# A change to a kernel

A Trainium2 kernel in Tile. Each change is traced through the code before it is run; then its result is given, and at the end why.

## The inputs

From the reference program:

~~~python
D_MODEL = 1024
BATCH = 1
SEQ = 256
DEPTH = 2
DEC_BATCH = 8
DEC_SEQ = 1
PAST_LEN = 256
PAGE_SIZE = 128
N_A_LAYERS = DEPTH // 2
N_B_LAYERS = DEPTH - N_A_LAYERS
S5_GROUP = 16
S5_GROUPS = D_MODEL // S5_GROUP
S5_STATE = 64
DT_MIN = 1e-3
DT_MAX = 1e-1
D_FF = 4 * D_MODEL
HEAD_DIM = 64
N_Q_HEADS = D_MODEL // HEAD_DIM
N_KV_HEADS = 4
Q_PER_KV = N_Q_HEADS // N_KV_HEADS
N_BRANCH = 3
CMP_BLOCK = 32
SEL_BLOCK = 64
N_SEL = 16
WINDOW = 512
CMP_HIDDEN = 4 * HEAD_DIM
Q_BLOCK = 64
ROPE_THETA = 10000.0
RMS_EPS = 1e-6
FORCE_SCORE = 1e3
kernel_name = 's5_nsa_yoco_decoder_step'
~~~

The reference program's inputs, by name, type and shape:

~~~text
x_prompt: float32 [1, 256, 1024]
x_sample: float32 [8, 1, 1024]
cache_cmp_kv: float32 [20, 128, 2, 4, 64]
cache_slc_kv: float32 [20, 128, 2, 4, 64]
cache_win_kv: float32 [8, 256, 2, 4, 64]
state_s5: float32 [1, 8, 64, 64, 2]
page_table: int32 [8, 2]
norm_mix: float32 [2, 1024]
norm_mlp: float32 [2, 1024]
w_up: float32 [2, 1024, 4096]
w_down: float32 [2, 4096, 1024]
s5_a_re: float32 [1, 64, 64]
s5_a_im: float32 [1, 64, 64]
s5_log_dt: float32 [1, 64]
s5_b_re: float32 [1, 64, 64, 16]
s5_b_im: float32 [1, 64, 64, 16]
s5_c_re: float32 [1, 64, 16, 64]
s5_c_im: float32 [1, 64, 16, 64]
s5_d: float32 [1, 1024]
s5_w_glu: float32 [1, 1024, 2048]
kv_norm: float32 [1024]
w_kv: float32 [1024, 1536]
k_norm: float32 [3, 64]
cmp_pos: float32 [2, 32, 64]
cmp_w1: float32 [2, 2048, 256]
cmp_w2: float32 [2, 256, 64]
nsa_w_in: float32 [1, 1024, 1072]
q_norm: float32 [1, 64]
nsa_w_o: float32 [1, 1024, 1024]
~~~

## The kernel

This version passes the check below. Parts that the changes do not touch are left out, as marked.

~~~python
import math
from contextlib import ExitStack
import numpy as np
import concourse.bass as bass
import concourse.tile as tile
from concourse import mybir
from concourse.masks import make_identity
NEG = -1e30
def _rope_tab(pos):
    f = np.power(np.float32(10000.0), -np.arange(32, dtype=np.float32) / np.float32(32)).astype(np.float32)
    a = np.asarray(pos, np.float32)[:, None] * f[None]
    c, s = np.cos(a), np.sin(a)
    return np.concatenate([c, c], 1), np.concatenate([-s, s], 1)
def shape_constants():
    p = np.arange(128)
    d = {}
    d["mask4"] = (p[:, None] // 32 == np.arange(4)[None]) * 1.0
    d["tri"] = np.where(p[None, :] <= p[:, None], 0.0, NEG)
    d["bone"] = (p[:, None] // 64 == p[None, :] // 64) / 64.0
    rot = np.zeros((128, 128))
    for m in range(128):
        if m % 64 < 32:
# ... lines 23 to 30 left out
    d["cs256"] = np.stack([np.tile(c[0], 2), np.tile(np.abs(s[0]) * np.sign(s[0][63] if s[0][63] else 1), 2)], 1)
    d["cs256"][:, 1] = np.tile(np.concatenate([s[0][32:], s[0][32:]]), 2)
# ... lines 33 to 58 left out
def small_constants():
    p = np.arange(128)
    t = p % 64 // 16
    return np.concatenate([t[:, None] == t[None], p[:, None] == 16 * np.arange(4)[None],
                           p[:, None] % 16 == np.arange(16)[None],
                           (p // 16 % 2)[:, None] == np.arange(2)[None]], 1).astype(np.float32)
# ... lines 65 to 67 left out
AF = mybir.ActivationFunctionType
ALU = mybir.AluOpType
AX = mybir.AxisListType
PSUM = bass.MemoryType.PSUM
PI = math.pi
EPS = 1e-6
NT = 264
class Ctx:
    pass
def mult(eng, out, a, b):
    eng.tensor_tensor(out, a, b, ALU.mult)
EXPC = (0.4999999403953552, 0.16666419804096222, 0.04166772961616516, 0.008374846540391445, 0.0013859227765351534)
def exp_acc(nc, pool, out, x, shape):
    V = nc.vector
    t, k, r, q = (pool.tile(shape, F32, tag=f"ex{i}", name=f"ex{i}") for i in range(4))
    s2 = pool.tile(shape, I32, tag="ex4", name="ex4")
# ... lines 84 to 93 left out
def rsqrt_steps(nc, pool, out, v, shape, bufs=None):
    V = nc.vector
    y = pool.tile(shape, F32, tag="rs0", name="rs0", bufs=bufs)
    a = pool.tile(shape, F32, tag="rs1", name="rs1", bufs=bufs)
    s = pool.tile(shape, I32, tag="rs2", name="rs2", bufs=bufs)
# ... lines 99 to 109 left out
def rsqrt_bits(nc, pool, out, v, shape, bufs=None):
    for _ in rsqrt_steps(nc, pool, out, v, shape, bufs):
        pass
def together(a, b, nb=1):
    for _ in a:
        for _ in range(nb):
            next(b, None)
    for _ in b:
        pass
F = dict(n=2, o=7, q=4, r=5)
def s5_stage(K, filler):
    nc, A, O = K.nc, K.A, K.O
    ident, ps = K.ident, K.ps
    V, S, G = nc.vector, nc.scalar, nc.gpsimd
    p, sm, tp = K.s5p, K.s5s, K.s5t
    TT = V.tensor_tensor
    def e8(shape, name, dt=F32):
        return K.e8.tile(shape, dt, tag="e8", name=name)
    tl = sm.tile([128, 1], F32, name="tl")
    S.activation(tl, K.ones[:, 0:1], AF.Sin)
    al = sm.tile([128, 3, 32], F32, name="al")
    nc.sync.dma_start(al, A["s5_al"])
    K.ptab = sm.tile([1, 16], I32, name="ptab")
    nc.sync.dma_start(K.ptab, A["page_table"])
    Bl = p.tile([128, 2, 2, 16, 16], F32, name="Bl")
    gB = p.tile([128, 2, 16, 16], F32, name="gB")
    nc.scalar.dma_start(Bl, A["s5_b"])
    nc.scalar.dma_start(gB, A["s5_gain"])
    K.fs = fs = e8([128, 2336], "fs")
# ... lines 139 to 141 left out
    Cl = p.tile([128, 2, 2, 16, 16], F32, name="Cl")
    nc.scalar.dma_start(Cl, A["s5_c"])
    U = e8([128, 2, 8, 2, 73], "U")
# ... lines 145 to 153 left out
    Bb = p.tile([128, 2, 16, 32], F32, name="Bb")
    V.memset(Bb, 0.0)
    Fb = p.tile([128, 4, 2, 16, 32], F32, name="Fb")
    def zero(t, n):
        S.activation(t, K.ones[:, 0:1].to_broadcast([128, n]), AF.Copy, scale=0.0)
# ... lines 159 to 162 left out
    dt = sm.tile([128, 32], F32, name="dt")
    exp_acc(nc, sm, dt, al[:, 2], [128, 32])
    ad = sm.tile([128, 2, 32], F32, name="ad")
    TT(ad, al[:, 0:2], dt.unsqueeze(1).to_broadcast([128, 2, 32]), ALU.mult)
    ard, aid = ad[:, 0], ad[:, 1]
    kf = sm.tile([128, 32], F32, name="kf")
    MAGIC = 12582912.0
    V.tensor_scalar(kf, aid, 1.0 / (2 * PI), MAGIC, ALU.mult, ALU.add)
    V.tensor_scalar(kf, kf, MAGIC, None, ALU.subtract)
    rs = sm.tile([128, 2, 32], F32, name="rs")
# ... lines 173 to 179 left out
    PIF = 3.1415925
    V.tensor_scalar(r, r, PIF, -PIF, ALU.min, ALU.max)
    sc = sm.tile([128, 2, 32], F32, name="sc")
# ... lines 183 to 185 left out
    mag = sm.tile([128, 32], F32, name="mag")
    exp_acc(nc, sm, mag, ard, [128, 32])
    den = sm.tile([128, 32], F32, name="den")
    t0 = sm.tile([128, 32], F32, name="t0")
    t1 = sm.tile([128, 32], F32, name="t1")
    am1 = sm.tile([128, 32], F32, name="am1")
# ... lines 192 to 195 left out
    def table(n, name):
        return tuple(sm.tile([128, n, 2, 2, 16], F32, name=f"{name}{i}") for i in "xrq")
    def swapped(x):
        return x[:, :, :, ::-1]
    def as_mult(T, a, b, act=False):
        x, r_, q_ = (t[:, a:b].rearrange("p k h r s -> p (k h) r s") for t in T)
        n = 2 * (b - a)
        re = x[:, :, 0:1].to_broadcast([128, n, 2, 16])
        if act:
            S.activation(r_, re, AF.Copy)
            S.activation(q_[:, :, 0], x[:, :, 1], AF.Copy, scale=-1.0)
            S.activation(q_[:, :, 1], x[:, :, 1], AF.Copy)
        else:
            V.tensor_copy(r_, re)
            V.tensor_scalar(q_[:, :, 0], x[:, :, 1], -1.0, None, ALU.mult)
            V.tensor_copy(q_[:, :, 1], x[:, :, 1])
    def tmul(T, o, a, y, n):
        x, r_, q_ = T
        w = sm.tile([128, n, 2, 2, 16], F32, tag="tw", name="tw")
        TT(x[:, o:o + n], x[:, a:a + n], r_[:, y:y + 1].to_broadcast([128, n, 2, 2, 16]), ALU.mult)
        TT(w, swapped(x)[:, a:a + n], q_[:, y:y + 1].to_broadcast([128, n, 2, 2, 16]), ALU.mult)
        TT(x[:, o:o + n], x[:, o:o + n], w, ALU.add)
    PT = PX, PR, PQ = table(5, "p")
# ... lines 219 to 223 left out
    t2 = sm.tile([128, 32], F32, name="t2")
# ... lines 225 to 231 left out
    ZR = sm.tile([128, 2, 2, 16], F32, name="ZR")
    ZQ = sm.tile([128, 2, 2, 16], F32, name="ZQ")
# ... lines 234 to 246 left out
    CQ = sm.tile([128, 4, 2, 2, 16], F32, name="CQ")
# ... lines 248 to 252 left out
    def gain(h):
        TT(Bl[:, h], Bl[:, h], gB[:, h].unsqueeze(1).to_broadcast([128, 2, 16, 16]), ALU.mult)
    def big(shape):
        n = int(np.prod(shape[1:]))
        return tp.tile([128, 2048], F32, tag="big", name="big")[:, 0:n]
    def powers_in(h):
        E[h] = e8([128, 2, 16, 4, 16], f"E{h}")
        e3[h] = p.tile([128, 2, 16, 16], F32, tag="e3", name="e3")
# ... lines 261 to 272 left out
    def bbar_block(h):
        for b in range(2):
            hs = slice(64 * b, 64 * b + 64)
            S.activation(Bb[hs, :, :, 16 * b:16 * b + 16], e3[h][hs], AF.Copy)
    def transpose_in(h):
        ET[h] = e8([128, 8, 2, 128], f"ET{h}")
        ETf = ET[h].rearrange("p q r x -> p (q r) x")
        for i in range(0, 16, 4):
            pt = ps("tr")
            for j in range(4):
                q, ri = (i + j) // 2, (i + j) % 2
                nc.tensor.transpose(pt[:, 128 * j:128 * j + 128],
                                    E[h][:, ri, 2 * q:2 * q + 2].rearrange("p a t c -> p (a t c)"), ident)
            S.activation(ETf[:, i:i + 4], pt[:, 0:512].rearrange("p (n x) -> p n x", x=128), AF.Copy)
    St = K.e16.tile([128, 2, 32, 73], F32, tag="e16", name="St")
# ... lines 288 to 308 left out
    def powers_out(h):
        Fc[h] = e8([128, 4, 2, 16, 16], f"Fc{h}")
        sh = [128, 4, 2, 16, 16]
        kb = lambda x: x[:, 1:5, h].unsqueeze(4).to_broadcast(sh)
        TT(Fc[h], Cl[:, h].unsqueeze(1).to_broadcast(sh), kb(PR), ALU.mult)
        w = big(sh).rearrange("p (k r s c) -> p k r s c", k=4, r=2, c=16)
        TT(w, Cl[:, h, ::-1].unsqueeze(1).to_broadcast(sh), kb(PQ), ALU.mult)
        TT(Fc[h], Fc[h], w, ALU.add)
    def expand(h, a, n):
        for b in range(2):
            hs = slice(64 * b, 64 * b + 64)
            S.activation(Fb[hs, :, :, a:a + n, 16 * b:16 * b + 16].rearrange("p k r s c -> p (k r) s c"),
                         Fc[h][hs, :, :, a:a + n].rearrange("p k r s c -> p (k r) s c"), AF.Copy)
    Kb = [None, None]
    dgn = sm.tile([128, 8], F32, name="dgn")
    dsk = sm.tile([128, 8, 16], F32, name="dsk")
# ... lines 325 to 345 left out
    SX = sm.tile([128, 9, 3, 32], F32, name="sx")
    def scan_tables():
        hs2 = lambda t: t.rearrange("p (h s) -> p h s", h=2)
        V.tensor_copy(hs2(SX[:, 1, 1]), PX[:, 4, :, 0])
        V.tensor_copy(hs2(SX[:, 1, 2]), PQ[:, 4, :, 0])
        V.tensor_copy(hs2(SX[:, 1, 0]), PX[:, 4, :, 1])
        for o, n in ((2, 1), (3, 2), (5, 4)):
            x, y = SX[:, o:o + n, 1:3], o - 1
            w = sm.tile([128, 4, 2, 32], F32, tag="tw", name="sw")[:, 0:n]
            TT(x, SX[:, 1:1 + n, 1:3], SX[:, y:y + 1, 1:2].to_broadcast([128, n, 2, 32]), ALU.mult)
            TT(w, SX[:, 1:1 + n, 2:0:-1], SX[:, y:y + 1, 0:3:2].to_broadcast([128, n, 2, 32]), ALU.mult)
            TT(x, x, w, ALU.add)
            V.tensor_scalar(SX[:, o:o + n, 0], SX[:, o:o + n, 2], -1.0, None, ALU.mult)
    def step(dst, src, n, i):
        sh = [128, 2, 32, n]
        w = tp.tile([128, 2048], F32, tag="big", name="big")
        a, b_ = (w[:, 512 * i:512 * i + 512].rearrange("p (r s n) -> p r s n", r=2, n=8)[:, :, :, 0:n] for i in range(2))
        x, o = St[:, :, :, src:src + n], St[:, :, :, dst:dst + n]
        TT(a, x, SX[:, i, 1:2].to_broadcast([128, 2, 32]).unsqueeze(3).to_broadcast(sh), ALU.mult)
        TT(b_, x[:, ::-1], SX[:, i, 0:3:2].unsqueeze(3).to_broadcast(sh), ALU.mult)
        TT(o, o, a, ALU.add)
        TT(o, o, b_, ALU.add)
    def up():
        for i in range(1, 7):
            step(16 + 8 * i, 8 + 8 * i, 8, 1)
        step(9, 64, 7, 1)
    def carry():
        for s in range(1, 7):
            step(9 + s, 8 + s, 1, 8)
    def down(s0, n):
        sl = slice(s0, s0 + n)
        for r_ in (0, 1):
            for rev in (0, 1):
                w = big([128, n, 7, 7]).rearrange("p (s i x) -> p s i x", i=7, x=7)
                c = St[:, r_ ^ rev, sl, 9:16].unsqueeze(2).to_broadcast([128, n, 7, 7])
                m = SX[:, 1:8, 2 * r_ if rev else 1, sl].rearrange("p i s -> p s i").unsqueeze(3).to_broadcast([128, n, 7, 7])
                o = St[:, r_, sl, 16:72].rearrange("p s (i x) -> p s i x", x=8)[:, :, :, 1:8]
                TT(w, c, m, ALU.mult)
                TT(o, o, w, ALU.add)
    yh, yl = [None], [None]
    def conv(ft, py):
        for d in range(4):
            nc.tensor.matmul(py[:, 8 + 64 * d if d else 0:NT], Kb[ft // 4][:, ft % 4, d],
                             xh[:, ft, 8 if d else 0:NT - 64 * d], start=(d == 0), stop=False)
    def from_states(ft, py):
        for t in range(4):
            for ri in range(2):
                for qd in range(4):
                    sl = 4 * (ft % 4) + qd
                    c0 = 8 if t else 0
                    nc.tensor.matmul(py[32 * qd:32 * qd + 32, c0 + 64 * t:72 + 64 * t], Fb[:, t, ri, sl],
                                     St[:, ri, 16 * (ft // 4) + sl, c0:72], start=False, stop=(t == 3 and ri == 1))
        ge = tp.tile([128, NT], F32, tag="ge", name="ge", bufs=2)
        S.activation(ge, py[:, 0:NT], AF.Gelu_apprx_tanh)
        S.activation(yh[0][:, ft], ge, AF.Copy)
        return ge
# ... lines 402 to 405 left out
    vm = sm.tile([128, 73], F32, name="vm")
    V.tensor_reduce(vm, pm[:, 0:511].rearrange("p (k n) -> p n k", k=7), AX.X, ALU.add)
    V.tensor_scalar(vm, vm, 1.0 / 1024, EPS, ALU.mult, ALU.add)
    rB = sm.tile([128, 73], F32, name="rB")
    rsqrt_bits(nc, sm, rB, vm, [128, 73])
    def scaled(h):
        u = U[:, h].rearrange("p q b n -> p (q b) n")
        TT(u, u, rB.unsqueeze(1).to_broadcast([128, 16, 73]), ALU.mult)
# ... lines 414 to 422 left out
    rb = sm.tile([128, NT], F32, name="rb")
# ... lines 424 to 446 left out
    for ft in range(6):
# ... lines 448 to 450 left out
    for ft in (6, 7):
# ... lines 452 to 454 left out
    def rests(fts):
        for ft in fts:
            TT(yl[0][:, ft], ges[ft], yh[0][:, ft].bitcast(F32), ALU.subtract)
# ... lines 458 to 462 left out
        for ft in range(s0 // 4, (s0 + n) // 4):
# ... lines 464 to 472 left out
    def finals():
# ... lines 474 to 485 left out
        X = fs[:, 1536:1632].rearrange("p (k s) -> p k s", k=3)
# ... lines 487 to 491 left out
        V.tensor_scalar(fin[:, 1], fin[:, 1], -1.0, None, ALU.mult)
        nc.sync.dma_start(O["s5_prompt"], fs[:, 1888:1952])
        yield
    K.finals = finals()
    filler(1000)
    return yh[0], yl[0]
def wload(K, src):
    raw = K.wr.tile([128, 8, 128], F32, tag="raw", name="raw")
    K.nc.sync.dma_start(raw, src)
    return raw
def wsplit(K, raw, n=8, parts=None):
    nc = K.nc
    for c in range(0, n, 4):
        h = K.wh.tile([128, 4, 128], F32R, tag="wh", name="wh")
        l = K.wh.tile([128, 4, 128], F32R, tag="wl", name="wl")
        for cols, src in parts or [(slice(0, 128), raw)]:
            nc.scalar.activation(h[:, :, cols], src[:, c:c + 4], AF.Copy)
            nc.vector.tensor_tensor(l[:, :, cols], src[:, c:c + 4], h[:, :, cols].bitcast(F32), ALU.subtract)
        for k in range(4):
            yield c + k, h[:, k], l[:, k]
def mm3(nc, out, wh, wl, xh, xl, start, stop):
    nc.tensor.matmul(out, wh, xh, start=start, stop=False)
    nc.tensor.matmul(out, wh, xl, start=False, stop=False)
    nc.tensor.matmul(out, wl, xh, start=False, stop=stop)
def split_x(K, src, h, l, g=None):
    nc = K.nc
    if g is None:
        nc.scalar.activation(h, src, AF.Copy)
        nc.vector.tensor_tensor(l, src, h.bitcast(F32), ALU.subtract)
    else:
        nc.scalar.activation(h, src, AF.Copy, scale=g)
        nc.vector.scalar_tensor_tensor(l, src, g, h.bitcast(F32), ALU.mult, ALU.subtract)
class Norm:
    def __init__(self, K):
        self.K = K
        self.acc = K.act.tile([128, NT], F32, tag="nacc", name="nacc")
        self.n = 0
    def add(self, x):
        nc, K = self.K.nc, self.K
        if self.n == 0:
            nc.scalar.activation(self.acc, x, AF.Square)
        else:
            sq = K.tmp.tile([128, NT], F32, tag="t", name="sq")
            nc.scalar.activation(sq, x, AF.Square)
            nc.gpsimd.tensor_tensor(self.acc, self.acc, sq, ALU.add)
        self.n += 1
    def meansq(self):
        nc, K = self.K.nc, self.K
        pt = K.ps("tr")
        nc.tensor.matmul(pt[:, 0:NT], K.ones, self.acc, start=True, stop=True)
        v = K.act.tile([128, NT], F32, tag="nv", name="nv")
        nc.vector.tensor_scalar(v, pt[:, 0:NT], 1.0 / 1024, EPS, ALU.mult, ALU.add)
        return v
def glu(K, gh, gl, xp, x, on_tile):
    nc = K.nc
    wv = K.A["s5_w_glu"]
    for m in range(8):
        pts = []
        for i in (1, 0):
            raw = wload(K, wv[i, m])
            pt = K.ps("mm")
            pts.append(pt)
            for k, h, l in wsplit(K, raw):
                mm3(nc, pt[:, 0:NT], h, l, gh[:, k], gl[:, k], k == 0, k == 7)
            if i == 1:
                sg = K.tmp.tile([128, NT], F32, tag="t", name="sg")
                nc.scalar.activation(sg, pt[:, 0:NT], AF.Sigmoid)
        z = K.tmp.tile([128, NT], F32, tag="t", name="z")
# ... lines 560 to 565 left out
def mlp(K, layer, xh, xl, norm, x, on_tile, side):
    nc = K.nc
    wu, wd = K.A["w_up"][layer], K.A["w_down"][layer]
    hh = [K.hid.tile([128, 8, NT], F32R, tag=f"hh{i}", name=f"hh{i}") for i in range(4)]
    hl = [K.hid.tile([128, 8, NT], F32R, tag=f"hl{i}", name=f"hl{i}") for i in range(4)]
    for m in range(32):
        raw = wload(K, wu[m])
        pt = K.ps("mm")
        for k, h, l in wsplit(K, raw):
            mm3(nc, pt[:, 0:NT], h, l, xh[:, k], xl[:, k], k == 0, k == 7)
        r = K.tmp.tile([128, NT], F32, tag="t", name="r")
        nc.scalar.activation(r, pt[:, 0:NT], AF.Relu)
        a = K.tmp.tile([128, NT], F32, tag="t", name="a")
        nc.vector.tensor_tensor(a, r, r, ALU.mult)
        split_x(K, a, hh[m // 8][:, m % 8], hl[m // 8][:, m % 8])
        if m == 0:
            r2 = norm.meansq()
            nc.vector.reciprocal(r2, r2)
        side(m)
    for m in range(8):
        pt = K.ps("mm")
        for q in range(4):
            raw = wload(K, wd[m, q])
            for k, h, l in wsplit(K, raw):
                mm3(nc, pt[:, 0:NT], h, l, hh[q][:, k], hl[q][:, k],
                    q + k == 0, q == 3 and k == 7)
        z = K.tmp.tile([128, NT], F32, tag="t", name="z")
# ... lines 593 to 595 left out
NP = 'm'
PDP = ()
PDA = ()
CPA = (0,)
PO = 'po'
NEG = -1e30
NPOOL = 20
def e8(K, shape, name, dt=F32):
    return K.e8.tile(shape, dt, tag="e8", name=name)
def comp_loads(K):
    nc = K.nc
    c = K.cp
    K.w2 = c.tile([128, 4, 64], F32, name="w2")
    nc.sync.dma_start(K.w2, K.A["cmp_w2"].rearrange("(x p) e -> p x e", p=128))
    K.gk = c.tile([128, 4, 64], F32, name="gk")
    nc.sync.dma_start(K.gk.rearrange("p a d -> p (a d)"), K.A["gains"].broadcast_to((128, 256)))
def comp_setup(K):
    nc = K.nc
    c = K.cp
    nc.gpsimd.tensor_scalar(K.gk[:, 3], K.gk[:, 3], 0.125, None, ALU.mult)
    K.ccT = c.tile([128, 2, 64], F32, name="ccT")
    rope_tables(K, K.ccT[:, 0], K.ccT[:, 1], K.cst("ccC"), K.cst("ccS"), 0)
    K.bias = c.tile([128, 4], F32, name="cbias")
    K.vcs = c.tile([128, 2, 64], F32, name="vcs")
    K.kcT = c.tile([128, 2, 64], F32, name="kcT")
def rope_tables(K, T1, T2, c, s, gi):
    g = K.gk[:, gi]
    G = K.nc.gpsimd
    G.tensor_tensor(T1, c, g, ALU.mult)
    G.tensor_tensor(T2[:, 0:32], s[:, 0:32], g[:, 32:64], ALU.mult)
    G.tensor_tensor(T2[:, 32:64], s[:, 32:64], g[:, 0:32], ALU.mult)
def comp_norm(K, pool, out, src, n):
    nc, V = K.nc, K.nc.vector
    sq = pool.tile([n, 64], F32, tag="cn", name="csq", bufs=3)
    ss = pool.tile([n, 1], F32, tag="cs1", name="css", bufs=2)
    nc.scalar.activation(sq, src, AF.Square, accum_out=ss)
    V.tensor_scalar(ss, ss, 1.0 / 64, EPS, ALU.mult, ALU.add)
    ri = pool.tile([n, 1], F32, tag="cs1", name="cri", bufs=2)
    rsqrt_bits(nc, pool, ri, ss, [n, 1])
    y = pool.tile([n, 64], F32, tag="cn", name="cy", bufs=3)
    t = pool.tile([n, 64], F32, tag="cn", name="ct", bufs=3)
# ... lines 637 to 641 left out
def sample_compress(K):
    nc = K.nc
    S, V, G = nc.scalar, nc.vector, nc.gpsimd
    K.pages = [nc.sync.value_load(K.ptab[0:1, i:i + 1]) for i in range(16)]
    w1v = K.A["cmp_w1"]
    def load(s, hf):
        blk = K.fil.tile([128, 17, 8, 16], F32, tag="blk", name="blk", bufs=3)
        f = lambda t: t.rearrange("p l x -> p (l x)")
        for pg in range(16):
            nc.sync.dma_start(f(blk[:, pg]), K.A["cache_cmp"][s, hf, bass.ds(K.pages[pg], 1)].rearrange("o p x -> (o p) x"))
        nc.sync.dma_start(f(blk[:, 16]), K.A["cmp_pos"][s, hf])
        return blk
    def load_w(s, lc):
        w = K.wr.tile([128, 4, 256], F32, tag="raw", name="w1")
        nc.sync.dma_start(w, w1v[s][:, 4 * lc:4 * lc + 4])
        return w
    w = {(0, lc): load_w(0, lc) for lc in range(2)}
    blk = {(0, 0): load(0, 0)}
    yield
    blk[0, 1] = load(0, 1)
    for lc in (2, 3):
        w[0, lc] = load_w(0, lc)
    yield
    comp_loads(K)
    blk[1, 0] = load(1, 0)
    yield
    for s in range(2):
        pts = [K.ps("fl"), K.ps("fl")]
        for lc in range(4):
            for l in range(4):
                for hf in range(2):
                    ll = 4 * lc + l
                    nc.tensor.matmul(pts[hf][:, 0:272], w[s, lc][:, l, 128 * hf:128 * hf + 128], blk[s, lc // 2][:, :, ll % 8],
                                     start=(ll == 0), stop=(ll == 15))
                if l == 1:
                    yield
            if s == 0:
                w[1, lc] = load_w(1, lc)
            if s == 0 and lc == 1:
                blk[1, 1] = load(1, 1)
            yield
        if s == 0:
            comp_setup(K)
            K.chid = e8(K, [128, 2, 2, 256], "chid")
        for hf in range(2):
            bi = K.bias[:, 2 * s + hf:2 * s + hf + 1]
# ... lines 688 to 690 left out
def comp_tail(K):
    nc = K.nc
    for bh in range(2):
# ... lines 694 to 699 left out
        kc = K.ld.tile([128, 64], F32, tag="cn", name="kc", bufs=3)
# ... lines 701 to 707 left out
def sample_keys(K):
    nc = K.nc
    S, V, G = nc.scalar, nc.vector, nc.gpsimd
    yield from comp_tail(K)
    K.KTs = [e8(K, [128, 2, 2, 522], f"KTs{i}") for i in range(4)]
    for b in range(8):
        kt = K.KTs[b // 2][:, b % 2]
        G.tensor_copy(kt[:, :, 0:8], K.kcT[:, :, 8 * b:8 * b + 8])
        for pg in range(2):
            nc.sync.dma_start(kt[:, :, 8 + 128 * pg:136 + 128 * pg], K.A["slc_kT"][bass.ds(K.pages[2 * b + pg], 1)]
                              .rearrange("o p g t -> (o p) g t"))
        nc.sync.dma_start(kt[:, :, 265:521], K.A["win_kT"][b])
        yield
def attn_tables(K):
    nc = K.nc
    K.gvec = K.tb.tile([128, 4], F32, name="gvec")
    nc.scalar.dma_start(K.gvec, K.A["gain_cols"])
    nc.vector.tensor_scalar(K.gvec[:, 3:4], K.gvec[:, 3:4], 0.125, None, ALU.mult)
    K.triR = K.tb.tile([128, 128], F32R, name="triR")
    nc.vector.tensor_copy(K.triR, K.cst("tri"))
    K.identR = K.tb.tile([128, 128], F32R, name="identR")
    nc.vector.tensor_copy(K.identR, K.ident)
    K.T = {}
    for nm, gi in (("slc", 1), ("win", 2), ("q", 3)):
        t1, t2 = (K.tb.tile([128, 2, 64], F32, name=f"T{i}{nm}") for i in range(2))
# ... lines 733 to 735 left out
        K.T[nm] = (t1, t2)
def kv_setup(K):
    at = K.at
    K.sK = at.tile([128, 12, 8], F32, name="sK")
    K.KTp = at.tile([128, 2, 2, 256], F32, name="KTp")
    K.Vp = at.tile([128, 2, 2, 256], F32, name="Vp")
    K.vnew = at.tile([8, 2, 256], F32, name="vnew")
    K.Qbd = at.tile([128, 8, 2, 32], F32, name="Qbd")
    K.nc.gpsimd.memset(K.Qbd, 0.0)
    K.kv, K.done = {}, {}
def token_scales(K, norm):
    nc, V = K.nc, K.nc.vector
    at, ak = K.at, K.ak
# ... lines 749 to 753 left out
    vt = ak.tile([128, 3], F32, name="vt")
# ... lines 755 to 757 left out
    K.rt = at.tile([128, 3], F32, name="rt")
    rsqrt_bits(nc, ak, K.rt, vt, [128, 3])
    K.et = at.tile([128, 2], F32, name="et")
    V.tensor_scalar(K.et, vt[:, 0:2], EPS, None, ALU.mult)
    K.es = at.tile([128, 8], F32, name="es")
    V.tensor_scalar(K.es, vx[:, 0:8], EPS, None, ALU.mult)
    pr = K.ps("tr")
    for i, (n, o) in enumerate(((128, 8), (128, 136), (8, 0))):
        dg = ak.tile([128, 128], F32, tag="dg", name="dg", bufs=2)
        V.tensor_scalar(dg[0:n, 0:n], K.ident[0:n, 0:n], K.rt[0:n, i:i + 1], None, ALU.mult)
        nc.tensor.matmul(pr[:, o:o + n], K.ones[0:n], dg[0:n, 0:n], start=True, stop=True)
    K.rstd = at.tile([128, NT], F32, name="rstd")
    nc.scalar.activation(K.rstd, pr[:, 0:NT], AF.Copy)
def kv_dense(K, br, xh, xl, queue, side):
    nc = K.nc
    wv = K.A["w_kv"]
    kv = K.kv[br] = K.ak.tile([128, 4, NT], F32, tag="kv", name="kv", bufs=3)
    for j in range(4):
        raw = wload(K, wv[4 * br + j])
        pt = K.ps("mm")
        for k, h, l in wsplit(K, raw):
            mm3(nc, pt[:, 0:NT], h, l, xh[:, k], xl[:, k], k == 0, k == 7)
        nc.scalar.activation(kv[:, j], pt[:, 0:NT], AF.Copy)
        K.done[br] = j + 1
        if br > 0 and j == 1:
            queue.append(kv_post(K, br))
        side()
def kv_scale(K):
    kv = K.kv[0]
    K.nc.vector.tensor_tensor(kv, kv, K.rstd.unsqueeze(1).to_broadcast([128, 4, NT]), ALU.mult)
def token_major(K, tag, tiles):
    pt = K.ps(tag)
    for qt in range(2):
        for j in range(2):
            o = 256 * qt + 128 * j
            K.nc.tensor.transpose(pt[:, o:o + 128], tiles[:, j, 8 + 128 * qt:136 + 128 * qt], K.ident)
    return pt.rearrange("p (q x) -> p q x", q=2)
def feature_major(K, tag, out, src):
    pt = K.ps(tag)
    for j in range(2):
        for qt in range(2):
            o = 256 * j + 128 * qt
            K.nc.tensor.transpose(pt[:, o:o + 128], src[:, qt, 128 * j:128 * j + 128], K.ident)
    K.nc.scalar.activation(out, pt.rearrange("p (j t) -> p j t", j=2), AF.Copy)
def kv_post(K, br):
    nc = K.nc
    S, V, G = nc.scalar, nc.vector, nc.gpsimd
    kv, nm = K.kv[br], ("cmp", "slc", "win")[br]
    if br == 0:
        nc.sync.dma_start(K.O["cmp_kv"], kv)
        yield
        return
    tm = K.ak.tile([128, 2, 512], F32, tag="tmk", name="tm", bufs=2)
# ... lines 811 to 820 left out
    G.tensor_copy(K.Vp[:, :, br - 1], tm[:, :, 256:512])
    nc.sync.dma_start(K.O[f"{nm}_kv_prompt"].rearrange("(q p) x -> p q x", q=2), tm)
    yield
    ps8 = K.ps("tr")
# ... lines 825 to 828 left out
def norm_rope(K, out, src, T):
    nc = K.nc
    S, V, G = nc.scalar, nc.vector, nc.gpsimd
    aq = K.aq
    h4 = lambda t: t.rearrange("p q (h d) -> p q h d", d=64)
    ss = aq.tile([128, 2, 4], F32, tag="tss", name="ss", bufs=3)
    t = aq.tile([128, 2, 256], F32, tag="tsq", name="t", bufs=2)
# ... lines 836 to 844 left out
    ri = aq.tile([128, 2, 4], F32, tag="tri", name="ri", bufs=3)
    rsqrt_bits(nc, aq, ri, ss, [128, 2, 4], 3)
    (G if "m" in NP else V).tensor_tensor(h4(out), h4(out), ri.unsqueeze(3).to_broadcast([128, 2, 4, 64]), ALU.mult)
def prompt_blocks(K, kv, s):
    nc = K.nc
    for gp in range(2):
        for g2 in range(2):
            for l in range(2):
                src = kv[64 * g2:64 * g2 + 64, 2 * s + gp, 8:NT].rearrange("p (n t l) -> p l n t", n=8, l=2)[:, l]
                dst = K.blkP[64 * l:64 * l + 64, s].rearrange("p t (n g) -> p g n t", g=4)[:, 2 * gp + g2]
                if l == 0:
                    nc.scalar.activation(dst, src, AF.Copy)
                else:
                    nc.vector.tensor_copy(dst, src)
def compress_weights(K):
    w1v = K.A["cmp_w1"]
    K.w1p = [e8(K, [128, 2, 4, 256], f"w1p{i}") for i in range(2)]
    for lc in range(4):
        K.nc.sync.dma_start(K.w1p[lc // 2][:, lc % 2], w1v[0][:, 4 * lc:4 * lc + 4])
def prompt_compress(K):
    nc = K.nc
    S, V, G = nc.scalar, nc.vector, nc.gpsimd
    at, ak = K.at, K.ak
    w1v = K.A["cmp_w1"]
    hid = ak.tile([128, 2, 2, 32], F32, name="hidP")
    K.blkP = ak.tile([128, 2, 16, 32], F32, tag="QT", name="blkP", bufs=1)
    for s in range(2):
        prompt_blocks(K, K.kv[0], s)
        if s == 1:
            yield
        pt = K.ps(PO)
        for lc in range(4):
            if s == 0:
                w = K.w1p[lc // 2][:, lc % 2]
            else:
                w = K.wr.tile([128, 4, 256], F32, tag="raw", name="w1")
                nc.sync.dma_start(w, w1v[s][:, 4 * lc:4 * lc + 4])
            for l in range(4):
                nc.tensor.matmul(pt[32 * l:32 * l + 32, 0:256], K.blkP[:, s, 4 * lc + l], w[:, l],
                                 start=(lc == 0), stop=(lc == 3))
            yield
        part = ak.tile([128, 256], F32, tag="part", name="part", bufs=1)
        S.activation(part, pt[:, 0:256], AF.Copy)
        ph = K.ps(PO)
        for hf in range(2):
            nc.tensor.matmul(ph[:, 32 * hf:32 * hf + 32], part[:, 128 * hf:128 * hf + 128], K.cst("selq"),
                             start=True, stop=True)
            S.activation(hid[:, s, hf], ph[:, 32 * hf:32 * hf + 32], AF.Gelu_apprx_tanh,
                         bias=K.bias[:, 2 * s + hf:2 * s + hf + 1])
    yield
    pc = K.ps(PO)
    for s in range(2):
        for hf in range(2):
            nc.tensor.matmul(pc[0:32, 64 * s:64 * s + 64], hid[:, s, hf], K.w2[:, 2 * s + hf],
                             start=(hf == 0), stop=(hf == 1))
    vc = ak.tile([32, 64], F32, name="vcp")
    V.tensor_copy(vc, pc[0:32, 64:128])
    kc = ak.tile([32, 64], F32, tag="cn", name="kcp", bufs=3)
    comp_norm(K, ak, kc, pc[0:32, 0:64], 32)
    yield
    K.kcb = at.tile([128, 2, 16], F32, name="kcb")
    G.memset(K.kcb, 0.0)
    pk = K.ps("tr")
    nc.tensor.transpose(pk[0:64, 0:32], kc, K.ident[0:32, 0:32])
    for g in range(4):
        S.activation(K.kcb[64 * (g % 2):64 * (g % 2) + 64, g // 2, 8 * (g % 2):8 * (g % 2) + 8],
                     pk[0:64, 0:32].rearrange("d (x g) -> d g x", g=4)[:, g], AF.Copy)
    pr = K.ps("tr")
    for gp in range(2):
        nc.tensor.matmul(pr[0:64, 64 * gp:64 * gp + 64], K.cst("selrep")[0:32, 64 * gp:64 * gp + 64], vc,
                         start=True, stop=True)
    K.vcm = at.tile([64, 2, 8, 64], F32, name="vcm")
    for gp in range(2):
        V.tensor_tensor(K.vcm[:, gp], pr[0:64, 64 * gp:64 * gp + 64].unsqueeze(1).to_broadcast([64, 8, 64]),
                        K.cst("mcv")[0:64].unsqueeze(2).to_broadcast([64, 8, 64]), ALU.mult)
    yield
def gates(K, xh, xl):
    nc = K.nc
    S, V, G = nc.scalar, nc.vector, nc.gpsimd
    at, ak = K.at, K.ak
    raw = K.wr.tile([128, 8, 48], F32, tag="raw", name="wg")
    nc.sync.dma_start(raw, K.A["w_gate"])
    pt = K.ps("mm")
    for k, h, l in wsplit(K, raw, parts=[(slice(0, 48), raw)]):
        mm3(nc, pt[0:48, 0:NT], h[:, 0:48], l[:, 0:48], xh[:, k], xl[:, k], k == 0, k == 7)
    g = ak.tile([48, NT], F32, name="gT")
    V.tensor_tensor(g, pt[0:48, 0:NT], K.rstd[0:48], ALU.mult)
    S.activation(g, g, AF.Sigmoid)
    S.activation(ak.tile([1, 1], F32, name="tle"), g[0:1, 0:1], AF.Exp)
    K.gp = at.tile([128, 2, 16, 3], F32, name="gp")
# ... lines 935 to 938 left out
    K.gs = at.tile([128, 2, 3], F32, name="gs")
    pg = K.ps("tr")
    for bh in range(2):
        lt = ak.tile([48, 4, 32], F32, tag="pct", name="glt", bufs=1)
# ... lines 943 to 947 left out
def q_dense(K, xh, xl, gp, queue):
    nc = K.nc
    S, V, G = nc.scalar, nc.vector, nc.gpsimd
    wv = K.A["w_q"][gp]
    for rp in range(2):
        for r in range(2):
            raw = wload(K, wv[2 * rp + r])
            pt = K.ps("mm")
            for k, h, l in wsplit(K, raw):
                mm3(nc, pt[:, 0:NT], h, l, xh[:, k], xl[:, k], k == 0, k == 7)
            S.activation(K.qr[gp][:, 2 * rp + r], pt[:, 0:NT], AF.Copy)
            if r == 1:
                G.tensor_copy(K.sK[:, 4 + 4 * gp + 2 * rp:6 + 4 * gp + 2 * rp], K.qr[gp][:, 2 * rp:2 * rp + 2, 0:8])
                queue.append(q_post(K, gp, rp))
            yield
def q_post(K, gp, rp):
    tag = "mm" if gp else "tr"
    r = slice(2 * rp, 2 * rp + 2)
    y = K.aq.tile([128, 2, 256], F32, tag="qn", name="qn", bufs=2)
    norm_rope(K, y, token_major(K, tag, K.qr[gp][:, r]), K.T["q"])
    yield
    feature_major(K, tag, K.QT[:, 4 * gp + 2 * rp:4 * gp + 2 * rp + 2], y)
    yield
def prompt_attn(K, oh, ol, side):
    nc = K.nc
    S, V, G = nc.scalar, nc.vector, nc.gpsimd
    aa = K.aa
    pcts = {}
    def cmp_branch(gp):
        cS = aa.tile([128, 2, 8, 8], F32, tag="cS", name="cS", bufs=1)
# ... lines 978 to 986 left out
        m = aa.tile([128, 2, 8], F32, tag="cm", name="cm", bufs=2)
# ... lines 988 to 991 left out
        dn = aa.tile([128, 2, 8], F32, tag="cd", name="cd", bufs=2)
# ... lines 993 to 1003 left out
        pcts[gp] = aa.tile([64, 256], F32, tag="pct", name="pct", bufs=2)
# ... lines 1005 to 1024 left out
    def softmax(gp, rp, u, banks):
        n = 4 if u == 0 else 2
        L = 512 // n
        out = []
        for g2 in range(2):
            head = (2 * gp + g2) * 4 + 2 * rp + max(u - 1, 0)
            sv = banks[g2].rearrange("p (n k) -> p n k", n=n)
            nm = aa.tile([128, n], F32, tag="nm", name="nm", bufs=6)
            den = aa.tile([128, n], F32, tag="den", name="den", bufs=6)
            P = aa.tile([128, 522], F32, tag="P", name="P", bufs=4)[:, 0:512].rearrange("p (n k) -> p n k", n=n)
# ... lines 1035 to 1044 left out
            else:
                (G if (u > 0, g2) in PDP else V).tensor_tensor(P, P, den.unsqueeze(2).to_broadcast([128, n, L]), ALU.mult)
            out.append(P)
        return out
    def transposed(gp, rp, u, Ps, PTs):
# ... lines 1050 to 1064 left out
    def values(gp, r, PT):
        po = K.ps(PO)
        nc.tensor.matmul(po[:, 0:256], K.vcm[:, gp, 2 * r:2 * r + 2].rearrange("p a d -> p (a d)"), pcts[gp],
                         start=True, stop=False)
        for br in range(2):
            for kt in range(2):
                for g2 in range(2):
                    g = 2 * gp + g2
                    rhs = PT[:, g2, br, 0:256] if kt == 0 else PT[:, g2, br, 256:384]
                    nc.tensor.matmul(po[64 * g2:64 * g2 + 64, 128 * kt:256], K.Vp[:, kt, br, 64 * g:64 * g + 64], rhs,
                                     start=False, stop=(br == 1 and kt == 1))
        split_x(K, po[:, 0:256], oh[:, 4 * gp + r, 8:NT], ol[:, 4 * gp + r, 8:NT])
    units = [(gp, rp, u) for gp in range(2) for rp in range(2) for u in range(3)]
    sc, sm = {}, {}
    n = len(units)
    cmp_branch(0)
    for i in range(n + 2):
# ... lines 1082 to 1085 left out
        if i >= 2:
            gp, rp, u = units[i - 2]
            if u == 0:
                PTs = [aa.tile([128, 2, 2, 384], F32, tag="PT", name="PT", bufs=3) for _ in range(2)]
# ... lines 1090 to 1093 left out
def rsqrt_pool(nc, pool, out, v, shape):
    G = nc.gpsimd
    y = pool.tile(shape, F32, tag="rs0", name="rs0")
    a = pool.tile(shape, F32, tag="rs1", name="rs1")
    s = pool.tile(shape, I32, tag="rs2", name="rs2")
    nc.vector.tensor_scalar(s, v.bitcast(I32), 1, None, ALU.logical_shift_right)
    nc.vector.tensor_scalar(y.bitcast(I32), s, -1.0, float(0x5F3759DF), ALU.mult, ALU.add)
    for i in range(3):
        G.tensor_tensor(a, y, y, ALU.mult)
        G.tensor_tensor(a, a, v, ALU.mult)
        G.tensor_scalar(a, a, -0.5, 1.5, ALU.mult, ALU.add)
        G.tensor_tensor(out if i == 2 else y, a, y, ALU.mult)
def sample_qk(K):
    nc = K.nc
    S, V, G = nc.scalar, nc.vector, nc.gpsimd
    at, ak = K.at, K.aa
    f = lambda t: t.rearrange("p a b -> p (a b)")
    sq = ak.tile([128, 12, 8], F32, name="ssq")
# ... lines 1112 to 1114 left out
    v = ak.tile([128, 4, 8, 4], F32, tag="pe", name="sv", bufs=1).rearrange("p a b c -> p (a b c)")[:, 0:96]
    V.tensor_tensor(v.rearrange("p (a b) -> p a b", b=8), pt[:, 0:96].rearrange("p (a b) -> p a b", b=8),
                    K.es.unsqueeze(1).to_broadcast([128, 12, 8]), ALU.add)
    ri = ak.tile([128, 96], F32, name="sri")
# ... lines 1119 to 1127 left out
    sR = at.tile([128, 12, 8], F32, name="sR")
# ... lines 1129 to 1131 left out
    for i in range(4):
        for br in range(2):
            G.tensor_copy(K.KTs[i][:, :, :, 264 + 257 * br].rearrange("p b g -> p g b"),
                          sR[:, 2 * br:2 * br + 2, 2 * i:2 * i + 2])
    nc.sync.dma_start(K.O["new_k"], sR[:, 0:4])
    nc.sync.dma_start(K.O["new_v"], K.vnew)
    for gp in range(2):
        for g2 in range(2):
# ... lines 1140 to 1142 left out
def load_values(K, bh):
    nc = K.nc
    t = [e8(K, [128, 4, 2, 256], f"vr{bh}{br}") for br in range(bh == 0, 2)]
    if bh == 0:
        t = [K.vr0.rearrange("p k n -> p (k n)")[:, 0:2048].rearrange("p (b g x) -> p b g x", b=4, g=2)] + t
    for b4 in range(4):
        b = 4 * bh + b4
        for pg in range(2):
            nc.sync.dma_start(t[0][:, b4, pg], K.A["slc_v"][bass.ds(K.pages[2 * b + pg], 1)]
                              .rearrange("o t x -> (o t) x"))
        nc.sync.dma_start(t[1][:, b4], K.A["cache_win_kv"][b, :, 256:512].rearrange("(g t) x -> t g x", t=128))
    return t
def sample_attn(K, oh, ol):
    nc = K.nc
    S, V, G = nc.scalar, nc.vector, nc.gpsimd
    aa = K.aa
    os = aa.tile([128, 8, 8], F32, name="os")
    vr = {0: load_values(K, 0)}
    for bh in range(2):
# ... lines 1162 to 1171 left out
        P = aa.tile([128, 522], F32, tag="sP", name="sP", bufs=1)
        m = aa.tile([128, 3], F32, tag="sm", name="sm", bufs=2)
        den = aa.tile([128, 3], F32, tag="sden", name="sden", bufs=2)
# ... lines 1175 to 1184 left out
        pe = aa.tile([128, 4, 8, 4], F32, tag="pe", name="pe", bufs=1)
# ... lines 1186 to 1188 left out
        pn = aa.tile([128, 2, 8], F32, tag="pn", name="pn", bufs=1)
# ... lines 1190 to 1195 left out
        pts = [K.tmp.tile([128, NT], F32, tag="t", name="pts") for _ in range(2)]
# ... lines 1197 to 1203 left out
        ptx = aa.tile([128, 3, 128], F32, tag="ptx", name="ptx", bufs=1)
# ... lines 1205 to 1217 left out
        t = K.tmp.tile([128, NT], F32, tag="t", name="so")[:, 0:256].rearrange("p (g d) -> p g d", g=4)
        V.tensor_tensor(t, po[:, 0:256].rearrange("p (g d) -> p g d", g=4),
                        K.cst("maskg").unsqueeze(2).to_broadcast([128, 4, 64]), ALU.mult)
        o = aa.tile([128, 64], F32, tag="so2", name="so2", bufs=1)
# ... lines 1222 to 1231 left out
        yield
    split_x(K, os, oh[:, :, 0:8], ol[:, :, 0:8])
def out_proj(K, oh, ol, x, split, on_tile):
    nc = K.nc
    wv = K.A["nsa_w_o"]
    def part(m, gps):
        n = 4 * len(gps)
        raw = K.wr.tile([128, n, 128], F32, tag="raw", name="raw")
        nc.sync.dma_start(raw, wv[m][:, 4 * gps[0]:4 * gps[0] + n])
        pt = K.ps("mm")
        for k, h, l in wsplit(K, raw, n):
            kk = 4 * gps[0] + k
            mm3(nc, pt[:, 0:NT], h, l, oh[:, kk], ol[:, kk], k == 0, k == n - 1)
        nc.vector.tensor_tensor(x[:, m], x[:, m], pt[:, 0:NT], ALU.add)
        if gps[-1] == 1:
            on_tile(m)
# ... lines 1248 to 1251 left out
def one(f, *a):
    f(*a)
    yield
def build(ctx, tc, A, O):
    nc = tc.nc
    K = Ctx()
    K.nc, K.tc, K.A, K.O = nc, tc, A, O
    _, off = shape_constants()
    cp = K.cp = ctx.enter_context(tc.tile_pool(name="cp", bufs=1))
    phase = ExitStack()
    pools = {}
    def psum(ctx, name, bufs):
        pool = ctx.enter_context(tc.tile_pool(name=name, bufs=1, space=PSUM))
        for tag in bufs:
            pools[tag] = pool, bufs[tag], tag
    K.ps = lambda tag: pools[tag][0].tile([128, 512], F32, tag=pools[tag][2], name="ps_" + tag, bufs=pools[tag][1])
# ... lines 1268 to 1270 left out
    ctile = cp.tile([128, wid], F32, name="cst")
    K.cst = lambda n: ctile[:, off[n][0]:off[n][1]]
    K.ident, K.mask4 = cp.tile([128, 128], F32, name="ident"), K.cst("mask4")
    make_identity(nc, K.ident)
    K.ones = cp.tile([128, 128], F32, name="ones")
    nc.vector.memset(K.ones, 1.0)
    K.vec = cp.tile([128, 198], F32, name="vec")
    K.e8 = ctx.enter_context(tc.tile_pool(name="e8", bufs=E8N))
    K.e16 = ctx.enter_context(tc.tile_pool(name="e16", bufs=1))
    def pair(a, b, dt):
        t = K.e16.tile([128, 2, 2336], dt, tag="e16", name=a + b)
        return [t[:, i, 0:2112].rearrange("p (k n) -> p k n", n=NT) for i in range(2)]
    K.wr = ctx.enter_context(tc.tile_pool(name="wr", bufs=4))
    K.load_cst = lambda: nc.sync.dma_start(ctile, A["cst"])
    ft = lambda dt, name: e8(K, [128, 8, NT], name, dt)
    K.wh = ctx.enter_context(tc.tile_pool(name="wh", bufs=4))
    with ExitStack() as es:
        K.fil = es.enter_context(tc.tile_pool(name="fil", bufs=1))
        K.s5p = es.enter_context(tc.tile_pool(name="s5", bufs=1))
        K.s5s = es.enter_context(tc.tile_pool(name="s5s", bufs=1))
        K.s5t = es.enter_context(tc.tile_pool(name="s5t", bufs=1))
        es.enter_context(tc.manual_schedule())
        steps = sample_compress(K)
        def filler(n):
            for _ in range(n):
                next(steps, None)
        gh, gl = s5_stage(K, filler)
    K.act = ctx.enter_context(tc.tile_pool(name="act", bufs=1))
    K.tmp = ctx.enter_context(tc.tile_pool(name="tmp", bufs=6))
    K.tb = ctx.enter_context(tc.tile_pool(name="tb", bufs=1))
    x = ft(F32, "x")
    xh, xl = pair("xh", "xl", F32R)
    n1 = Norm(K)
    def on1(m):
        split_x(K, x[:, m], xh[:, m], xl[:, m], K.vec[:, 16 + m:17 + m])
        n1.add(x[:, m])
        if m > 0:
            with after(nc.vector):
                next(K.finals, None)
    def after(eng):
        return tc.issue_after([i for i in nc.cur_bb.bb.instructions if i.engine == eng.engine][-1])
    with tc.issue_after(K.last_scan):
        glu(K, gh, gl, K.xp, x, on1)
    with ExitStack() as es:
        K.hid = es.enter_context(tc.tile_pool(name="hid", bufs=1))
        kh, kl = pair("kh", "kl", F32R)
        n2 = Norm(K)
        def on2(m):
            split_x(K, x[:, m], kh[:, m], kl[:, m], K.vec[:, 32 + m:33 + m])
            n2.add(x[:, m])
            if m == 1:
                compress_weights(K)
            with after(nc.sync):
                nc.sync.dma_start(O["win_old"][m], A["cache_win_kv"][m, 1:256])
        K.ld = es.enter_context(tc.tile_pool(name="ld", bufs=2))
        keys = sample_keys(K)
        def side(m):
            if m < 4 or m % 2 == 0:
                next(keys, None)
            if m == 10:
                with after(nc.gpsimd), after(nc.vector):
                    attn_tables(K)
# ... lines 1333 to 1336 left out
    with ExitStack() as es:
        K.at = es.enter_context(tc.tile_pool(name="at", bufs=1))
        K.aq = es.enter_context(tc.tile_pool(name="aq", bufs=1))
        K.QT = K.at.tile([128, 8, 256], F32, name="QT")
        with ExitStack() as ek:
            K.ak = ek.enter_context(tc.tile_pool(name="ak", bufs=1))
            kv_setup(K)
            queue, comp, qs = [], [], []
            def steps_of(plan):
                it = iter(plan)
                def step():
                    while queue and next(queue[0], "end") == "end":
                        queue.pop(0)
                    for c in next(it, ""):
                        next((comp if c == "c" else qs)[0], None)
                return step
            def split_q():
                K.qh, K.ql = ft(F32R, "qh"), ft(F32R, "ql")
                for m in range(8):
                    split_x(K, x[:, m], K.qh[:, m], K.ql[:, m], K.vec[:, 8 + m:9 + m])
                    yield
            qs.append(split_q())
            def step_0():
                if not K.kv.get("scales"):
                    K.kv["scales"] = True
                    token_scales(K, n2)
            kv_dense(K, 0, kh, kl, queue, step_0)
            kv_scale(K)
            queue.append(kv_post(K, 0))
            comp.append(prompt_compress(K))
            step = steps_of(PLAN)
            kv_dense(K, 1, kh, kl, queue, step)
            K.qr = {0: K.ak.tile([128, 4, NT], F32, tag="kv", name="qr0", bufs=3)}
            def do_kv2():
                kv_dense(K, 2, kh, kl, queue, step)
            def do_q0():
                for _ in q_dense(K, K.qh, K.ql, 0, queue):
                    step()
            for f in (do_kv2, do_q0) if KVQ else (do_q0, do_kv2):
                f()
            gates(K, K.qh, K.ql)
            step()
            qr1, K.vr0 = pair("qr1", "vr0", F32)
            K.qr[1] = qr1[:, 0:4]
            queue1 = []
            q1 = q_dense(K, K.qh, K.ql, 1, queue1)
            for i in range(Q1):
                next(q1)
                step()
            while queue:
                step()
            for _ in comp[0]:
                pass
        oh, ol = ft(F32R, "oh"), ft(F32R, "ol")
        with ExitStack() as ek:
            K.aa = ek.enter_context(tc.tile_pool(name="aa", bufs=1))
            steps = {"s": one(sample_qk, K), "a": sample_attn(K, oh, ol)}
            def side(i, cmp_branch):
                steps.setdefault("d", one(cmp_branch, 1))
                for c in SIDE.get(i, ""):
                    if c == "q":
                        with after(nc.tensor):
                            next(q1, None)
                    else:
                        next(steps[c] if c in steps else queue1[int(c)], None)
            prompt_attn(K, oh, ol, side)
            for _ in q1:
                pass
            for g in queue1 + [steps[c] for c in "dsa"]:
                for _ in g:
                    pass
        yh, yl = ft(F32R, "yh"), ft(F32R, "yl")
        n3 = Norm(K)
        def on3(m):
            split_x(K, x[:, m], yh[:, m], yl[:, m], K.vec[:, 24 + m:25 + m])
            n3.add(x[:, m])
        out_proj(K, oh, ol, x, SPLIT, on3)
    with ExitStack() as es:
        K.hid = es.enter_context(tc.tile_pool(name="hid", bufs=1))
        def on4(m):
            nc.sync.dma_start(O["y"][m], x[:, m])
        mlp(K, 1, yh, yl, n3, x, on4, lambda m: None)
E8N = 7
PSC = dict(fl=2, tr=3)
PSA = dict(mm=3)
PSB = dict(sc=2,po=1)
SIDE = {0: "0", 1: "q0", 2: "1s", 3: "1", 4: "ad", 5: "aa", 6: "aa", 7: "aa", 8: "aa", 9: "aa", 10: "a"}
Q1 = 3
KVQ = 0
PLAN = ('cccc', 'qqq', 'qqq', 'qq', '', 'c', 'c', 'c', 'c', 'c', '', 'c', 'c', 'c', 'c', 'c')
SPLIT = 3
_OUTS = (("y", (8, 128, 264)), ("cmp_kv", (128, 4, 264)), ("slc_kv_prompt", (256, 512)), ("win_kv_prompt", (256, 512)),
         ("win_old", (8, 255, 512)), ("new_k", (128, 4, 8)), ("new_v", (8, 2, 256)),
         ("s5_prompt", (128, 64)), ("s5_sample", (128, 512)))
def tiles(w, k=8):
    K_, M = w.shape
    return w.reshape(K_ // (128 * k), k, 128, M // 128, 128).transpose(3, 0, 2, 1, 4)
def inputs_of(x):
# ... lines 1435 to 1454 left out
    return dict(
# ... lines 1456 to 1471 left out
        cmp_pos=np.repeat(pos[..., None], 16, -1).reshape(2, 2, 128, 128),
        cmp_w1=x["cmp_w1"].reshape(2, 16, 128, 256).transpose(0, 2, 1, 3),
        cmp_w2=x["cmp_w2"].reshape(512, 64), cst=shape_constants()[0])
def outputs_of(r):
# ... lines 1476 to 1487 left out
def kernel(**inputs):
# ... lines 1489 to 1492 left out
    ins, A, O = {}, {}, {}
    for n, a in arr.items():
        a = np.ascontiguousarray(a)
        ins[n + "_in"] = a
        A[n] = nc.dram_tensor(n + "_in", a.shape, mybir.dt.from_np(a.dtype), kind="ExternalInput").ap()
    for n, s in _OUTS:
        O[n] = nc.dram_tensor(n + "_out", s, F32, kind="ExternalOutput").ap()
# ... lines 1500 to 1505 left out
~~~

## The check

Each version is built for the chip and then run in the instruction-level simulator with its race detector on. The run must end, and the outputs must be finite and agree with the reference within bounds. A version can fail by a data race, a semaphore race, a deadlock, NaN or inf, wrong values, a read of memory that it has not written, or a refusal by the build. The simulator fills memory that was never written with NaN and refuses most reads of bytes that still belong to an earlier tile. Tile gives a tile its slot at its first write; tiles of one tag take their slots in the order in which the code first writes them, while other ready work may be reordered; a deadlock over slots is found when the kernel is built. The race detector takes semaphore waits and drains, with what follows from them, as order. Queue order serves between TensorE's matmuls and transposes, except in the row-tile case below; on another engine it does not order a compute instruction's write after an earlier compute instruction's read, whatever the distance. It also counts as data races, when nothing orders them, two engines on one PSUM bank and 32-partition quadrant, reads included; two matmuls from different row tiles of one tiling mode into one bank and quadrant; and two Pool instructions in which different Q7 cores both read or both write the same 16 partitions, the cores being counted from each operand's start partition. A wait on an engine's compute instruction covers its earlier compute instructions. Most reads of SBUF or PSUM bytes last written under another tensor's name are refused, padding included.

## Change 1, to the kernel above

~~~diff
--- before.py
+++ after.py
@@ -856,11 +856,6 @@
                     nc.scalar.activation(dst, src, AF.Copy)
                 else:
                     nc.vector.tensor_copy(dst, src)
-def compress_weights(K):
-    w1v = K.A["cmp_w1"]
-    K.w1p = [e8(K, [128, 2, 4, 256], f"w1p{i}") for i in range(2)]
-    for lc in range(4):
-        K.nc.sync.dma_start(K.w1p[lc // 2][:, lc % 2], w1v[0][:, 4 * lc:4 * lc + 4])
 def prompt_compress(K):
     nc = K.nc
     S, V, G = nc.scalar, nc.vector, nc.gpsimd
@@ -874,11 +869,8 @@
             yield
         pt = K.ps(PO)
         for lc in range(4):
-            if s == 0:
-                w = K.w1p[lc // 2][:, lc % 2]
-            else:
-                w = K.wr.tile([128, 4, 256], F32, tag="raw", name="w1")
-                nc.sync.dma_start(w, w1v[s][:, 4 * lc:4 * lc + 4])
+            w = K.wr.tile([128, 4, 256], F32, tag="raw", name="w1")
+            nc.sync.dma_start(w, w1v[s][:, 4 * lc:4 * lc + 4])
             for l in range(4):
                 nc.tensor.matmul(pt[32 * l:32 * l + 32, 0:256], K.blkP[:, s, 4 * lc + l], w[:, l],
                                  start=(lc == 0), stop=(lc == 3))
@@ -1315,11 +1307,11 @@
         K.hid = es.enter_context(tc.tile_pool(name="hid", bufs=1))
         kh, kl = pair("kh", "kl", F32R)
         n2 = Norm(K)
+        K.qh, K.ql = ft(F32R, "qh"), ft(F32R, "ql")
         def on2(m):
             split_x(K, x[:, m], kh[:, m], kl[:, m], K.vec[:, 32 + m:33 + m])
             n2.add(x[:, m])
-            if m == 1:
-                compress_weights(K)
+            split_x(K, x[:, m], K.qh[:, m], K.ql[:, m], K.vec[:, 8 + m:9 + m])
             with after(nc.sync):
                 nc.sync.dma_start(O["win_old"][m], A["cache_win_kv"][m, 1:256])
         K.ld = es.enter_context(tc.tile_pool(name="ld", bufs=2))
@@ -1341,21 +1333,15 @@
         with ExitStack() as ek:
             K.ak = ek.enter_context(tc.tile_pool(name="ak", bufs=1))
             kv_setup(K)
-            queue, comp, qs = [], [], []
+            queue, comp = [], []
             def steps_of(plan):
                 it = iter(plan)
                 def step():
                     while queue and next(queue[0], "end") == "end":
                         queue.pop(0)
-                    for c in next(it, ""):
-                        next((comp if c == "c" else qs)[0], None)
+                    for _ in range(next(it, 0)):
+                        next(comp[0], None)
                 return step
-            def split_q():
-                K.qh, K.ql = ft(F32R, "qh"), ft(F32R, "ql")
-                for m in range(8):
-                    split_x(K, x[:, m], K.qh[:, m], K.ql[:, m], K.vec[:, 8 + m:9 + m])
-                    yield
-            qs.append(split_q())
             def step_0():
                 if not K.kv.get("scales"):
                     K.kv["scales"] = True
@@ -1423,7 +1409,7 @@
 SIDE = {0: "0", 1: "q0", 2: "1s", 3: "1", 4: "ad", 5: "aa", 6: "aa", 7: "aa", 8: "aa", 9: "aa", 10: "a"}
 Q1 = 3
 KVQ = 0
-PLAN = ('cccc', 'qqq', 'qqq', 'qq', '', 'c', 'c', 'c', 'c', 'c', '', 'c', 'c', 'c', 'c', 'c')
+PLAN = (0,) + 14 * (1,)
 SPLIT = 3
 _OUTS = (("y", (8, 128, 264)), ("cmp_kv", (128, 4, 264)), ("slc_kv_prompt", (256, 512)), ("win_kv_prompt", (256, 512)),
          ("win_old", (8, 255, 512)), ("new_k", (128, 4, 8)), ("new_v", (8, 2, 256)),
~~~

### Trace

1. Hunks in order.
 - `compress_weights` goes: tiles `w1p0`, `w1p1` (tag "e8") and four sync DMAs.
 - `prompt_compress`: for s=0 each `w` is now a `K.wr` tile, tag "raw", shape [128,4,256], loaded on sync, as s=1 already was.
 - mlp phase: `K.qh, K.ql = ft(F32R, ...)` (tag "e8") are created before `on2`. `on2` loses the `compress_weights` call and gains a `split_x` into them with gain columns 8+m of `K.vec`.
 - kv phase: `qs` and `split_q` go. `step` now counts `comp` steps only.
 - `PLAN` becomes `(0,) + 14 * (1,)`.

2. Names. Are any removed names still read? `K.w1p` was read only in the replaced branch of `prompt_compress`, and `compress_weights` was called only in `on2`. `qs` was used in `step` and `qs.append`, both replaced. `comp` is a list that receives `prompt_compress(K)` before `step = steps_of(PLAN)`, so `comp[0]` exists at the first call. An exhausted plan gives `next(it, 0)`, hence `range(0)`. No dangling name remains in the printed lines.

3. Slots of tag "e8", E8N = 7. At the old `on2(1)` the long-lived tiles were `x`, `KTs0..3`, `w1p0`, `w1p1`: 1+4+2 = 7. Now at `on2(0)` they are `x`, `KTs0..3`, `qh`, `ql`: again 7. Are earlier holders gone by then? `gh`, `gl` and `K.xp` are arguments of `glu`, whose calls precede the mlp. `fs` is read by `finals`, advanced in `on1` for m=1..7. `chid` is last needed by the compress tail that `sample_keys` runs first. The tail's body is left out.

4. Could `qh` get a slot before the KTs tiles and leave one stuck? `side(m)` advances `keys` for m = 0, 1, 2, 3, 4, 6, 8, ..., 30, which is 4+14 = 18 calls. `sample_keys` needs its eight b steps plus whatever `comp_tail` yields; that count is partly hidden. Even if a KTs tile came later, the sum is 7, so each of the seven has a slot of its own. The count closes it.

5. After the mlp, does holding `qh`, `ql` from earlier starve a later tile? Formerly `w1p` held the two slots until the s=0 matmuls, then `qh`, `ql` took them and kept them until the last `q_dense` read. Now `qh`, `ql` hold them throughout, and nothing needs `w1p`. The next printed e8 tiles are `oh`, `ol` and `vr01`, first written in `prompt_attn` and `load_values`. At that point the live set before the change was already `x`, four KTs, `qh`, `ql`. Release of `qh` and `ql` still follows `q1`, whose remaining step is taken at `SIDE` 1 ("q0"), before the first `values`. Nothing new waits on a later slot.

6. Size and legality of the new tiles. `ft` gives [128,8,264] at 4 bytes, which is 8448 bytes. The tag already holds `fs` with 2336×4 = 9344, so the slot does not grow. `split_x` with `g` is a ScalarE copy with a [128,1] scale and a VectorE `scalar_tensor_tensor`. It is the same form as the `kh` line above it, with all operands in SBUF from partition 0, so the Vector skill page's warning about inputs starting in different quadrants is not met.

7. Are the values split the right ones? `on2(m)` runs for each finished x[:, m]; the line before it splits the same x[:, m] into `kh`. In the kv phase no printed line writes `x`; the next write is `out_proj`, after attention. Gain columns 8..15 are unchanged. For m = 0, 3 and 7 the writes cover [:, 0], [:, 3] and [:, 7], all 264 columns, so after eight calls both tiles are full. The call inside mlp lies in lines 593 to 595, left out; that it covers all m is supported by `kh` depending on the same calls.

8. Neighbours in `on2`. After the split comes `with after(nc.sync)`, which takes the last sync instruction. At m=0 that was and is a weight load. At m=1 it was a `w1p` DMA and is now a `wd` load. The edge points backward in code, and the `win_old` DMA that it holds goes from DRAM to DRAM and takes no tile slot, so it closes no slot cycle.

9. The "raw" ring, 4 slots. A w1 tile is 4×256×4 = 4096 bytes, equal to [128,8,128] floats. Trip lc=0, s=0: a DMA fills all of `w`, then four matmuls read `w[:, l]` for l = 0..3. Could the DMA and its consumers form a cycle with the dense stream? The consumers need `K.blkP[:, 0]`, copied by ScalarE and VectorE from `K.kv[0]` after `kv_scale`. All of that is traced before `kv_dense(K, 1, ...)`. Each raw tile is released by instructions traced directly after its load, none of which needs a later raw tile. lc=3 repeats this. The cycle does not exist.

10. The plan by hand. Step calls: four in `kv_dense` 1, four in `do_q0` (KVQ = 0), four in `do_kv2`, one after `gates`, three for Q1. The comp generator yields 4 + 1 + 4 + 1 + 1 + 1 = 12 times. New: index 0 gives none; indices 1 to 4 run s=0, lc 0..3; index 5 runs part, `ph`, `hid` and `prompt_blocks(..., 1)`; indices 6 to 9 run s=1, lc 0..3; 10 to 12 the remainder; 13 ends it. `for _ in comp[0]` would take any rest.

11. Tag "kv" has 3 slots and four tiles: `kv0`, `kv1`, `qr0`, `kv2`. `kv2` needs a release, and one candidate is `kv0`, whose last compute reader is `prompt_blocks(..., 1)`. Does the new plan push that reader past `kv2`'s first write? The old plan ran four c steps at index 0 and the fifth at index 5. The new plan also puts the fifth at index 5, the second step of `do_q0`. `kv2` is first written in `do_kv2`, before index 8. The reader still precedes it, so `kv0` can be released.

12. PSUM tag "po", one bank. For s=0, `pt` is open over indices 1 to 4. Do other printed kv-phase pieces take `po`? `q_post` uses "tr" or "mm", and the dense loops use "mm". The middle of `kv_post` is left out, so its tag cannot be named. The four groups go to output partitions 32l..32l+31, separate quadrants. The Trainium skill's PSUM page scopes the `first_mm` clear to bank and written quadrants, so the starts do not clear one another. `ph` is written after `part` has read `pt`; Tile orders that reuse.

13. Dependents: `hid[:, s, hf]` is written for s=0 and s=1 before `pc` reads it, and `kcb` and `vcm` are written before `prompt_attn`. `q_dense` first runs in `do_q0`, after all `on2` writes. The removed DMAs carried only Tile-made waits, which go with them.

14. Weighing. No certain fault was found. The riskiest new access is the early first write of `qh`, `ql` in `on2(0)`, closed by the count of seven with `w1p` gone. Next is the delayed comp schedule against the three "kv" slots, closed by index 5 staying put. The residue is hidden slot use in left-out lines. The forecast is a pass.

Verdict before the run: it passes the check (chance of passing: 89 in 100).

### Result

The version passed the check. It also gave the right result on a Trainium2 chip.

## Why change 1 passed

A near version deadlocked:

~~~text
DeadlockException: Deadlock detected!
Tile qr1vr0_5687 (needed by I-6185, InstDMACopy from kernel.py::1151) is waiting for a slot of tag 'e16' of pool 'e16' (bufs=1); all of that tag's slots are held by khkl_2034.
Tile w1p0_3802 (needed by I-3804, InstDMACopy from kernel.py::863) is waiting for a slot of tag 'e8' of pool 'e8' (bufs=7); all of that tag's slots are held by KTs0_2253, KTs1_2254, KTs2_2255, KTs3_2256, qh_2036, ql_2037, x_1370.
Tile raw_5502 (needed by I-5503, InstDMACopy from kernel.py::500) is waiting for a slot of tag 'raw' (without tag= or offset=, a tile's tag is its name) of pool 'wr' (bufs=4); all of that tag's slots are held by w1_5297, w1_5372, w1_5421, w1_5496.
[cut]
~~~

From that version to this one:

~~~diff
--- before.py
+++ after.py
@@ -857,9 +857,4 @@
                 else:
                     nc.vector.tensor_copy(dst, src)
-def compress_weights(K):
-    w1v = K.A["cmp_w1"]
-    K.w1p = [e8(K, [128, 2, 4, 256], f"w1p{i}") for i in range(2)]
-    for lc in range(4):
-        K.nc.sync.dma_start(K.w1p[lc // 2][:, lc % 2], w1v[0][:, 4 * lc:4 * lc + 4])
 def prompt_compress(K):
     nc = K.nc
@@ -875,9 +870,6 @@
         pt = K.ps(PO)
         for lc in range(4):
-            if s == 0:
-                w = K.w1p[lc // 2][:, lc % 2]
-            else:
-                w = K.wr.tile([128, 4, 256], F32, tag="raw", name="w1")
-                nc.sync.dma_start(w, w1v[s][:, 4 * lc:4 * lc + 4])
+            w = K.wr.tile([128, 4, 256], F32, tag="raw", name="w1")
+            nc.sync.dma_start(w, w1v[s][:, 4 * lc:4 * lc + 4])
             for l in range(4):
                 nc.tensor.matmul(pt[32 * l:32 * l + 32, 0:256], K.blkP[:, s, 4 * lc + l], w[:, l],
@@ -1321,6 +1313,4 @@
             n2.add(x[:, m])
             split_x(K, x[:, m], K.qh[:, m], K.ql[:, m], K.vec[:, 8 + m:9 + m])
-            if m == 1:
-                compress_weights(K)
             with after(nc.sync):
                 nc.sync.dma_start(O["win_old"][m], A["cache_win_kv"][m, 1:256])
@@ -1420,5 +1410,5 @@
 Q1 = 3
 KVQ = 0
-PLAN = (4, 0, 0, 0, 0, 1, 1, 1, 1, 1, 0, 1, 1, 1, 1, 1)
+PLAN = (0,) + 14 * (1,)
 SPLIT = 3
 _OUTS = (("y", (8, 128, 264)), ("cmp_kv", (128, 4, 264)), ("slc_kv_prompt", (256, 512)), ("win_kv_prompt", (256, 512)),
~~~

The weak spot is tag "e8", with `E8N = 7`. By the mlp tail it holds `x`, `KTs0` to `KTs3` and, since this change writes them in `on2(0)`, `qh` and `ql`: seven tiles, each live until the kv phase or later.

The near version made the same early writes but kept `compress_weights(K)` at `m == 1`. Its message names exactly those seven as holders while `w1p0`, an eighth, waits at I-3804. `qh` and `ql` cannot be freed before the last `q_dense` reads, those of `q1`, which is traced after `raw_5502`. Likely those never came, because the `prompt_compress` matmuls for s=0 read `K.w1p` and could not run. The `w1` tiles for s=1 then held all four "raw" slots, which stopped `raw_5502` and the dense weight loads behind it. The wait on "e16", held by `khkl`, is likely a further consequence.

This version removes the eighth tile. `w = K.wr.tile([128, 4, 256], F32, tag="raw", name="w1")` now serves both s, and its four matmuls follow each load directly. The new `PLAN` spreads these steps, one per `step()`, with the fifth still at index 5, so `kv0` is read before `kv2` is first written. The slot rule comes from the stated check and the message.

The trace in hindsight. Steps 3 and 4 decided it: the count of seven, one slot each, is the holder list the near run prints. Step 9 was false in one sentence: the copies into `K.blkP[:, 0]` are not traced before `kv_dense(K, 1, ...)`. `prompt_compress` is a generator, so `prompt_blocks` for s=0 runs at its first `next`, which is index 1, inside `kv_dense(K, 1, ...)`. Only the writes of `K.kv[0]` and `kv_scale` come before it; the copies still precede the s=0 loads and matmuls, so the step's conclusion stands. Recounted: 8448 and 9344 bytes, 18 `side` advances, 12 yields of `prompt_compress`, and 16 `step` calls before `while queue` against 15 entries in `PLAN`.

Steps 3, 4, 7 and 12 leaned on left-out lines: the tail's reads of `chid` and its yields, the `on_tile` calls in `mlp`, and the PSUM tags in `kv_post`. The passing build settles that none of these closes a slot cycle, and the correct results settle that `qh` and `ql` are fully written. Keeping the old `PLAN` counts with the new "raw" loads is not run.

To carry over. When a change makes tiles live earlier in a shared tag, list every tile of that tag live at the new first write, and at each later first write of the tag while they are held, against `bufs`; here what held the spare slots, `w1p0` and `w1p1`, is removed in the same change and its readers moved to the "raw" ring, where the four matmuls that read each tile are traced directly after its load.
